# A change to a kernel

A Trainium2 kernel in Tile for eight cores. Each change is traced through the code before it is run; then its result is given, and at the end why.

## The inputs

From the reference program:

~~~python
D_MODEL = 1024
BATCH = 1
SEQ = 512
DEPTH = 1
HEAD_DIM = 64
NSA_HEADS = 8
NSA_KV_HEADS = 2
SWA_HEADS = 8
SWA_KV_HEADS = 2
N_HEADS = NSA_HEADS + SWA_HEADS
MIX_WIDTH = N_HEADS * HEAD_DIM
CMP_LEN = 32
CMP_STRIDE = 16
CMP_HIDDEN = 128
SEL_LEN = 64
N_SEL = 16
NSA_WINDOW = 512
NSA_Q_BLOCK = 64
SWA_WINDOW = 128
SWA_Q_BLOCK = 128
D_FF = 2816
CONV_W = 3
PLE_DIM = 256
RMS_EPS = 1e-6
NEG_INF = -1e30
FORCE_BONUS = 1e6
NSA_Q_W = NSA_HEADS * HEAD_DIM
NSA_KV_W = NSA_KV_HEADS * HEAD_DIM
NSA_GATE_W = 3 * NSA_HEADS
SWA_Q_W = SWA_HEADS * HEAD_DIM
SWA_KV_W = SWA_KV_HEADS * HEAD_DIM
IN_SPLITS = [NSA_Q_W] + [NSA_KV_W] * 6 + [NSA_GATE_W, SWA_Q_W, SWA_KV_W, SWA_KV_W]
IN_WIDTH = sum(IN_SPLITS)
IN_SPLIT_POINTS = [int(v) for v in np.cumsum(IN_SPLITS)[:-1]]
kernel_name = 'hybrid_nsa_swa_sink_convffn_block'
_drawn_inputs = setup_float32
def setup_float32(seed: int = 0) -> dict:
    key = jax.random.key(0)
    ks = jax.random.split(key, 24)
    f32 = jnp.float32
    L = DEPTH
    def nrm(k, shape, scale):
        return jax.random.normal(k, shape, f32) * scale
    def gain(k):
        return 1.0 + 0.02 * jax.random.normal(k, (L, D_MODEL), f32)
    return {
        'x': nrm(ks[0], (BATCH, SEQ, D_MODEL), 1.0),
        'p': nrm(ks[1], (DEPTH, BATCH, SEQ, PLE_DIM), 1.0),
        'attn_pre_g': gain(ks[2]),
        'w_in': nrm(ks[3], (L, D_MODEL, IN_WIDTH), D_MODEL ** -0.5),
        'cmp_pe_k': nrm(ks[4], (L, CMP_LEN, HEAD_DIM), 0.02),
        'cmp_w1_k': nrm(ks[5], (L, CMP_LEN * HEAD_DIM, CMP_HIDDEN), (CMP_LEN * HEAD_DIM) ** -0.5),
        'cmp_w2_k': nrm(ks[6], (L, CMP_HIDDEN, HEAD_DIM), CMP_HIDDEN ** -0.5),
        'cmp_pe_v': nrm(ks[7], (L, CMP_LEN, HEAD_DIM), 0.02),
        'cmp_w1_v': nrm(ks[8], (L, CMP_LEN * HEAD_DIM, CMP_HIDDEN), (CMP_LEN * HEAD_DIM) ** -0.5),
        'cmp_w2_v': nrm(ks[9], (L, CMP_HIDDEN, HEAD_DIM), CMP_HIDDEN ** -0.5),
        'sinks': nrm(ks[10], (L, SWA_HEADS), 1.0),
        'w_o': nrm(ks[11], (L, MIX_WIDTH, D_MODEL), MIX_WIDTH ** -0.5),
        'attn_post_g': gain(ks[12]),
        'mlp_pre_g': gain(ks[13]),
        'w_gate_up': nrm(ks[14], (L, D_MODEL, 2 * D_FF), D_MODEL ** -0.5),
        'conv_w': nrm(ks[15], (L, CONV_W, D_FF), CONV_W ** -0.5),
        'conv_b': nrm(ks[16], (L, D_FF), 0.01),
        'w_down': nrm(ks[17], (L, D_FF, D_MODEL), D_FF ** -0.5),
        'mlp_post_g': gain(ks[18]),
        'w_ple': nrm(ks[19], (L, PLE_DIM, D_MODEL), PLE_DIM ** -0.5),
        'w_ple_gate': nrm(ks[20], (L, D_MODEL, D_MODEL), D_MODEL ** -0.5),
    }
def setup_float32(seed=0):
    import zlib
    import numpy as np
    out = dict(_drawn_inputs(seed))
    spreads = {}
    factors = {'cmp_pe_k': 8.0,
     'cmp_pe_v': 6.058,
     'attn_post_g': 3.629,
     'mlp_pre_g': 3.42,
     'conv_b': 23.411,
     'mlp_post_g': 18.652}
    for name, (base, spread) in spreads.items():
        noise = np.random.default_rng([zlib.crc32(name.encode()), seed]).standard_normal(out[name].shape)
        drawn = base * np.exp(spread * noise) if base else spread * noise
        out[name] = __import__('jax').numpy.asarray(drawn.astype(out[name].dtype))
    for name, factor in factors.items():
        out[name] = (out[name] * factor).astype(out[name].dtype)
    return out
def setup_inputs():
    return {k: jnp.asarray(v).astype(jnp.bfloat16) for k, v in setup_float32(0).items()}
~~~

## The kernel

This version passes the check below. Parts that the changes do not touch are left out, as marked.

~~~python
import numpy as np
import concourse.bass as bass
from concourse import mybir
from concourse.libnrt import PhysicalAddress, get_dma_mask_from_physical, logical_to_physical_core_id
from concourse.kernels.custom_comms.subchip_allgather import plan
from concourse.kernels.custom_comms.operand import DstId, remote_transfer
BF = mybir.dt.bfloat16
F32 = mybir.dt.float32
ACT = mybir.ActivationFunctionType
ALU = mybir.AluOpType
AX = mybir.AxisListType
G8 = [list(range(8))]
EPS = 1e-6
NEG = -1e30
def input_shard_spec():
    return {}
def _slopes():
    s = np.exp2(-8.0 * (np.arange(16, dtype=np.float64) + 1.0) / 16)
    return np.stack([s[8:], s[:8]], axis=1).astype(np.float32)
def kernel(tc, ins, outs):
    nc = tc.nc
    out = outs[0]
    R = nc.partition_id()
# ... lines 24 to 29 left out
    with tc.sbuf_pool(name="const", bufs=1) as cp, \
         tc.sbuf_pool(name="work", bufs=2) as wp, \
         tc.psum_pool(name="ps", bufs=1) as pp:
        def sb(shape, dt, name, tag=None):
            return cp.tile(shape, dt, name=name, tag=tag or name)
        def mmps(name="mm"):
            return pp.tile([128, 512], F32, tag="mm", name=name, bufs=4)
        def tpps(name="tp"):
            return pp.tile([128, 1024], BF, tag="mm", name=name, bufs=4)
        def ops(name="o"):
            return pp.tile([128, 512], F32, tag="o", name=name, bufs=4)
        E = mybir.EngineType
        order = tc.manual_schedule(engines={E.PE, E.Activation, E.DVE, E.SP, E.Pool})
        order.__enter__()
        def gate(dma, ins):
            tc.add_manual_dep(dma.ins, ins.ins.name,
                              mybir.DependencyInfo(mybir.DependencyClass.Sync, mybir.DependencyReason.DATA), reason="load gate")
        epst = sb([128, 1], F32, "epst")
        nc.vector.memset(epst[:], EPS)
        dmy = sb([128, 1], F32, "dmy")
        def preload(func):
            nc.scalar.activation(dmy[:], epst[:], func)
        idb = sb([128, 128], BF, "idb")
        nc.gpsimd.memset(idb[:], 0.0)
        nc.gpsimd.affine_select(idb[:], idb[:], pattern=[[-1, 128]], base=0, channel_multiplier=1,
                                compare_op=ALU.not_equal, fill=1.0)
        idf = sb([128, 128], F32, "idf")
        nc.vector.tensor_copy(idf[:], idb[:])
        onesb = sb([128, 128], BF, "onesb")
        nc.vector.memset(onesb[:], 1.0)
        stage = sb([24, 128], BF, "stage")
        preload(ACT.Sqrt)
        xn = sb([128, 4, 1024], BF, "xn", "xnhall")
        nc.sync.dma_start(out=xn[:, 0, :], in_=x[0:128, :])
        stg0 = sb([8, 128], BF, "stg0")
        nc.scalar.dma_start(out=stg0[:], in_=ins["attn_pre_g"][0].rearrange("(c p) -> c p", p=128))
        for i, nm in enumerate(["attn_post_g", "mlp_pre_g", "mlp_post_g"]):
            nc.gpsimd.dma_start(out=stage[i * 8:(i + 1) * 8, :], in_=ins[nm][0].rearrange("(c p) -> c p", p=128))
        for i in range(1, 4):
            nc.sync.dma_start(out=xn[:, i, :], in_=x[i * 128:(i + 1) * 128, :])
        wkv = sb([128, 8, 128], BF, "wkv")
        nc.sync.dma_start(out=wkv[:, :, 0:64], in_=w_in[:, :, bass.ds(1024 + 128 * q4 - 512 * q2 + g64, 64)])
        nc.sync.dma_start(out=wkv[:, :, 64:128], in_=w_in[:, :, bass.ds(512 + 128 * q4 + 1048 * q2 + g64, 64)])
        wq = sb([128, 8, 128], BF, "wq")
        nc.sync.dma_start(out=wq[:, :, 0:64], in_=w_in[:, :, bass.ds(R * 64, 64)])
        nc.sync.dma_start(out=wq[:, :, 64:128], in_=w_in[:, :, bass.ds(1304 + R * 64, 64)])
        wgt = sb([128, 8, 3], BF, "wgt")
        nc.sync.dma_start(out=wgt[:], in_=w_in[:, :, bass.ds(1280 + R * 3, 3)])
        w1 = sb([128, 2, 32, 128], BF, "w1", "w1fall")
        w1d = [ins[nm][0].rearrange("(l d) h -> d l h", d=64) for nm in ("cmp_w1_k", "cmp_w1_v")]
        nc.sync.dma_start(out=w1[64:128, 0], in_=w1d[0])
        nc.sync.dma_start(out=w1[64:128, 1, 0:16], in_=w1d[1][:, 0:16])
        pes = sb([32, 128], BF, "pes")
        nc.gpsimd.dma_start(out=pes[:, 0:64], in_=ins["cmp_pe_k"][0])
        nc.gpsimd.dma_start(out=pes[:, 64:128], in_=ins["cmp_pe_v"][0])
        slp = sb([128, 2], F32, "slp")
        nc.gpsimd.dma_start(out=slp[:], in_=slopes_d[bass.ds(R, 1), :].to_broadcast([128, 2]))
        cst = sb([128, 1], BF, "cst")
        nc.gpsimd.dma_start(out=cst[:], in_=ins["sinks"][0:1, bass.ds(R, 1)].to_broadcast([128, 1]))
        wo = sb([128, 8, 1024], BF, "wo")
        wg = sb([128, 8, 704], BF, "wg")
        wgd = ins["w_gate_up"][0].rearrange("(c p) f -> p c f", p=128)
        wd = sb([128, 3, 1024], BF, "wd")
        wpl = sb([128, 2, 1024], BF, "wpl")
        kio = sb([128, 512], F32, "kio", "kmg")
        nc.gpsimd.iota(kio[:], pattern=[[1, 512]], base=-384, channel_multiplier=0, allow_small_or_imprecise_dtypes=True)
        pio = sb([128, 4], F32, "pio")
        nc.gpsimd.iota(pio[:], pattern=[[-128, 4]], base=0, channel_multiplier=1, allow_small_or_imprecise_dtypes=True)
        cio = sb([128, 4, 31], F32, "cio")
        nc.gpsimd.iota(cio[:], pattern=[[0, 4], [16, 31]], base=31, channel_multiplier=0, allow_small_or_imprecise_dtypes=True)
        mD = sb([128, 128], BF, "mD")
        nc.gpsimd.memset(mD[:], 0.0)
        nc.gpsimd.affine_select(mD[:], mD[:], pattern=[[1, 128]], base=0, channel_multiplier=-1, compare_op=ALU.is_ge, fill=NEG)
        mS = sb([128, 128], BF, "mS")
        nc.gpsimd.memset(mS[:], 0.0)
        nc.gpsimd.affine_select(mS[:], mS[:], pattern=[[-1, 128]], base=-1, channel_multiplier=1, compare_op=ALU.is_ge, fill=NEG)
        vld = sb([128, 4], F32, "vld")
        nc.gpsimd.memset(vld[:], 1.0)
        nc.gpsimd.affine_select(vld[:], vld[:], pattern=[[128, 4]], base=-31, channel_multiplier=1, compare_op=ALU.is_ge, fill=0.0)
        def warm(n):
            f = ops("warm")
            for _ in range(n):
                nc.tensor.matmul(f[:], lhsT=idb[:], rhs=idb[:].unsqueeze(1).to_broadcast([128, 4, 128]), start=True, stop=True)
        xt = sb([128, 8, 512], BF, "xt")
        ss = sb([128, 4], F32, "ss")
# ... lines 115 to 117 left out
        junk = wp.tile([128, 1024], BF, name="junk", bufs=1)
# ... lines 119 to 122 left out
        for i in range(4):
# ... lines 124 to 134 left out
            for c in range(nd, 8):
                nc.scalar.activation(xt[:, c, i * 128:(i + 1) * 128], tq[:, c * 128:(c + 1) * 128], ACT.Copy, scale=gn[:, c:c + 1])
        def proj(w):
            ps = mmps("prj")
            for c in range(8):
                nc.tensor.matmul(ps[:], lhsT=w[:, c, :], rhs=xt[:, c, :], start=(c == 0), stop=(c == 7))
            return ps
# ... lines 142 to 145 left out
        YP = ((0, 1), (2, 3), (4, 5), (6,), (7,))
# ... lines 147 to 149 left out
        sems = cc.sems
        kvps = ops("kvps")
        rps = ops("rps")
        for i in range(4):
            if i == 3:
                for t in range(4):
                    nc.tensor.matmul(rps[:, t * 128:(t + 1) * 128], lhsT=rr[:, t:t + 1].to_broadcast([128, 128]), rhs=idf[:], start=True, stop=True)
            for c in range(8):
                nc.tensor.matmul(kvps[:, i * 128:(i + 1) * 128], lhsT=wkv[:, c, :], rhs=xt[:, c, i * 128:(i + 1) * 128], start=(c == 0), stop=(c == 7))
        rbc = sb([128, 512], F32, "rbc")
        nc.scalar.copy(rbc[:], rps[:])
        preload(ACT.Exp)
        kv = sb([128, 512], BF, "kv")
        kvi = nc.vector.tensor_tensor(kv[:], kvps[:], rbc[:], op=ALU.mult)
        gate(nc.sync.dma_start(out=w1[64:128, 1, 16:32], in_=w1d[1][:, 16:32]), kvi)
        nc.sync.dma_start(out=wo[0:64], in_=ins["w_o"][0, 0:512].rearrange("(r d) f -> d r f", d=64))
        nc.sync.dma_start(out=wo[64:128], in_=ins["w_o"][0, 512:1024].rearrange("(r d) f -> d r f", d=64))
        sem = sems[0]
        for arm in tc.SwitchCoreId([mybir.EngineType.Pool], n=256):
            me = plan(4, arm.node_id_4 & 1)[arm.pa.phys]
            for w in me.writes[me.rank:] + me.writes[:me.rank]:
                pa = PhysicalAddress.from_phys(w.dst)
                cc.remote_dma_fused([remote_transfer(dst_ids=[DstId(rid=pa.rid, pnc=pa.pnc)], dma_engine_mask=0xffff,
                                                     remote_sem=sem.sem, src=kv[:], dst=kvg[:, me.rank, :])])
        cc.wait_inc(sem, 64, acquire=[kvg[:]])
        tN = sb([128, 512], F32, "tN", "tng")
        nc.vector.tensor_scalar(tN[:], kio[:], slp[:, 0:1], None, op0=ALU.mult)
        nc.gpsimd.affine_select(tN[:], tN[:], pattern=[[-1, 512]], base=384, channel_multiplier=1, compare_op=ALU.is_ge, fill=NEG)
        tS = sb([128, 256], F32, "tS")
        nc.vector.tensor_scalar(tS[:], kio[:, 256:512], slp[:, 1:2], None, op0=ALU.mult)
        nc.gpsimd.affine_select(tS[:], tS[:], pattern=[[-1, 256]], base=128, channel_multiplier=1, compare_op=ALU.is_ge, fill=NEG)
        nc.gpsimd.affine_select(tS[:], tS[:], pattern=[[1, 256]], base=-1, channel_multiplier=-1, compare_op=ALU.is_ge, fill=NEG)
        tC = sb([128, 4, 31], F32, "tC")
        nc.vector.tensor_scalar(tC[:], cio[:], slp[:, 0:1], None, op0=ALU.mult)
        nc.gpsimd.affine_select(tC[:], tC[:], pattern=[[128, 4], [-16, 31]], base=-31, channel_multiplier=1, compare_op=ALU.is_ge, fill=NEG)
        bN = sb([128, 4], F32, "bN")
        nc.vector.tensor_scalar(bN[:], pio[:], slp[:, 0:1], None, op0=ALU.mult)
        bS = sb([128, 2], F32, "bS")
        nc.vector.tensor_scalar(bS[:], pio[:, 0:2], slp[:, 1:2], None, op0=ALU.mult)
        w2 = sb([128, 2, 64], BF, "w2")
        nc.gpsimd.dma_start(out=w2[:, 0, :], in_=ins["cmp_w2_k"][0])
        nc.gpsimd.dma_start(out=w2[:, 1, :], in_=ins["cmp_w2_v"][0])
        xon = sb([64, 1024], BF, "xon")
        xsrc = x.rearrange("(t r a) d -> r a t d", t=4, r=8)
        pn = sb([64, 256], BF, "pn")
        psrc = ins["p"][0, 0].rearrange("(t r a) d -> r a t d", t=4, r=8)
        for t in range(4):
            nc.gpsimd.dma_start(out=xon[t::4, :], in_=xsrc[bass.ds(R, 1), :, t, :].rearrange("o a d -> (o a) d"))
            nc.gpsimd.dma_start(out=pn[t::4, :], in_=psrc[bass.ds(R, 1), :, t, :].rearrange("o a d -> (o a) d"))
        cvs = sb([4, 352], BF, "cvs")
        nc.gpsimd.dma_start(out=cvs[0:3, :], in_=ins["conv_w"][0, :, bass.ds(R * 352, 352)])
        nc.gpsimd.dma_start(out=cvs[3:4, :], in_=ins["conv_b"][0:1, bass.ds(R * 352, 352)])
        skq = sb([128, 2], F32, "skq")
        nc.vector.tensor_tensor(skq[:, 0:1], bS[:, 0:1], cst[:], op=ALU.add)
        nc.vector.tensor_scalar(skq[:, 1:2], skq[:, 0:1], -1.0, None, op0=ALU.mult)
        qT = sb([128, 512], BF, "qT")
        ps = proj(wq)
        nc.vector.scalar_tensor_tensor(qT[:], ps[:], 0.125, rbc[:], op0=ALU.mult, op1=ALU.mult)
        pep = tpps("pep")
        nc.tensor.transpose(pep[64:128, 0:32], pes[:, 0:64], idb[0:32, 0:32])
        nc.tensor.transpose(pep[64:128, 32:64], pes[:, 64:128], idb[0:32, 0:32])
        pe = sb([128, 2, 32], BF, "pe")
        nc.vector.tensor_copy(pe[64:128].rearrange("p j l -> p (j l)"), pep[64:128, 0:64])
        gtp = ops("gtp")
        for i in range(4):
            for c in range(8):
# ... lines 216 to 222 left out
        nmf = sb([128, 4, 4], F32, "nmf")
        nmb = sb([128, 4, 4], BF, "nmb")
        jb = wp.tile([128, 512], BF, name="jb", bufs=1)
# ... lines 226 to 232 left out
            nc.gpsimd.memset(a[:, 0:8], 0.0)
            ab.append(a)
        QK = {1: (qT[0:64], kvg[0:64, 2]), 2: (qT[0:64], kvg[0:64, 0]), 3: (qT[64:128], kvg[64:128, 2])}
        def pass1(ty, tiles=range(4)):
            q, k = QK[ty]
            mm0 = None
            for i in tiles:
                j0 = 0 if ty < 3 else max(i - 1, 0)
                n = (i + 1 - j0) * 128
                s = mmps("s")
                mm = nc.tensor.matmul(s[:, 0:n], lhsT=q[:, i * 128:(i + 1) * 128], rhs=k[:, j0 * 128:j0 * 128 + n], start=True, stop=True)
                mm0 = mm0 or mm
                tab = tN[:, 512 - n:512] if ty < 3 else tS[:, 256 - n:256]
                nc.vector.tensor_tensor_reduce(jb[:, 0:n], s[:, 0:n], tab, scale=-1.0, scalar=3e38 if ty < 3 else skq[:, 1:2],
                                               op0=ALU.add, op1=ALU.min, accum_out=nmf[:, ty, i:i + 1])
            if tiles[-1] == 3:
                nc.vector.tensor_copy(nmb[:, ty, :], nmf[:, ty, :])
            return mm0
        PT = {}
        def pass2(ty, ds=None):
            q, k = QK[ty]
            for d in ds or range(4 if ty < 3 else 2):
                st = mmps("st")
                nb = 4 - d
                n = nb * 128
                for j in range(nb):
                    nc.tensor.matmul(st[:, j * 128:(j + 1) * 128], lhsT=k[:, j * 128:(j + 1) * 128],
                                     rhs=q[:, (j + d) * 128:(j + d + 1) * 128], start=(j == 0), stop=False)
                msk = mD if d == 0 else (mS if ty == 3 else None)
                for j in range(nb):
                    nc.tensor.matmul(st[:, j * 128:(j + 1) * 128], lhsT=nmb[:, ty, j + d:j + d + 1].to_broadcast([128, 128]),
                                     rhs=idb[:], start=False, stop=(msk is None and j == nb - 1))
                if msk is not None:
                    for j in range(nb):
                        nc.tensor.matmul(st[:, j * 128:(j + 1) * 128], lhsT=idb[:], rhs=msk[:], start=False, stop=(j == nb - 1))
                pt = sb([128, 512], BF, f"pt{ty}{d}")
                nc.scalar.activation(pt[:, 0:n], st[:, 0:n], ACT.Exp, bias=(bN if ty < 3 else bS)[:, d:d + 1])
                PT[ty, d] = pt
        hp = ops("hp")
        hbias = sb([128, 2], F32, "hbias")
        def comp_bias(j):
            for l in range(32):
                nc.tensor.matmul(hp[:, 62 + j:63 + j], lhsT=w1[64:128, j, l, :], rhs=pe[64:128, j, l:l + 1], start=(l == 0), stop=(l == 31))
        def comp_hid(j):
            src = kvg[64:128, j].rearrange("p (n l) -> p n l", l=16)
            for l in range(32):
                rhs = src[:, 0:31, l] if l < 16 else src[:, 1:32, l - 16]
                nc.tensor.matmul(hp[:, j * 31:(j + 1) * 31], lhsT=w1[64:128, j, l, :], rhs=rhs, start=(l == 0), stop=(l == 31))
        def pv(ty, o, i):
            sl, vi = {1: (1, 0), 2: (2, 1), 3: (3, 2)}[ty]
            dd = range(i + 1) if ty < 3 else range(2 if i else 1)
            for d in dd:
                nc.tensor.matmul(o[:, i * 65:(i + 1) * 65], lhsT=PT[ty, d][:, (i - d) * 128:(i - d + 1) * 128],
                                 rhs=vn[:, i - d, vi, :], start=(d == 0), stop=(d == dd[-1]))
        def v4(o):
            return o[:, 0:260].rearrange("p (t e) -> p t e", t=4)
        onat = sb([128, 4, 128], BF, "onat")
        W = sb([128, 3, 4], F32, "W")
        acc = sb([128, 4, 64], F32, "acc")
        acc2 = sb([128, 4, 64], F32, "acc2")
        def weigh(ty, o, dst):
            nc.vector.reciprocal(W[:, ty, :], v4(o)[:, :, 64])
            nc.vector.tensor_tensor(W[:, ty, :], W[:, ty, :], gt[:, :, ty], op=ALU.mult)
            nc.vector.tensor_tensor(dst[:], v4(o)[:, :, 0:64], W[:, ty, :].unsqueeze(2).to_broadcast([128, 4, 64]), op=ALU.mult)
        comp_bias(0)
        warm(2)
        pass1(1)
        vtp = pp.tile([128, 1024], BF, tag="o", name="vtp", bufs=4)
        for i in range(4):
            nc.tensor.transpose(vtp[:, i * 128:(i + 1) * 128], kvg[:, 3, i * 128:(i + 1) * 128], idb[:])
        for i in range(4):
            nc.tensor.transpose(vtp[:, 512 + i * 64:512 + (i + 1) * 64], kvg[0:64, 1, i * 128:(i + 1) * 128], idb[0:64, 0:64])
        nc.scalar.copy(vn[:, :, 0::2, 0:64], vtp[:, 0:512].rearrange("p (t j d) -> p t j d", t=4, j=2))
        nc.scalar.copy(vn[:, :, 1, 0:64], vtp[:, 512:768].rearrange("p (t d) -> p t d", t=4))
        comp_hid(0)
        warm(2)
        pass1(3)
        warm(1)
        comp_bias(1)
        comp_hid(1)
        hid = sb([128, 2, 31], F32, "hid")
        h2_ = sb([128, 62], F32, "h2_")
        hb = sb([128, 62], BF, "hb")
        hidf = hid[:].rearrange("p j n -> p (j n)")
        pass2(1, (0, 1))
        pass1(2, (0,))
        nc.vector.tensor_copy(hbias[:], hp[:, 62:64])
        nc.vector.tensor_tensor(hid[:], hp[:, 0:62].rearrange("p (j n) -> p j n", j=2), hbias[:].unsqueeze(2).to_broadcast([128, 2, 31]), op=ALU.add)
        pass1(2, (1,))
        nc.vector.tensor_tensor(h2_[:], hidf, hidf, op=ALU.mult)
        pass2(1, (2, 3))
        pass1(2, (2,))
        nc.vector.tensor_scalar(h2_[:], h2_[:], 0.044715, 1.0, op0=ALU.mult, op1=ALU.add)
        nc.vector.tensor_tensor(h2_[:], h2_[:], hidf, op=ALU.mult)
        pass1(2, (3,))
        nc.scalar.activation(h2_[:], h2_[:], ACT.Tanh, scale=0.7978845608028654)
        nc.vector.scalar_tensor_tensor(hb[:], h2_[:], 1.0, hidf, op0=ALU.add, op1=ALU.mult)
        pass2(3)
        cps = ops("cps")
        nc.tensor.matmul(cps[0:64, 0:31], lhsT=w2[:, 0, :], rhs=hb[:, 0:31], start=True, stop=True)
        nc.tensor.matmul(cps[0:31, 64:128], lhsT=hb[:, 31:62], rhs=w2[:, 1, :], start=True, stop=True)
        kcT = sb([64, 31], BF, "kcT")
        nc.vector.tensor_scalar(kcT[:], cps[0:64, 0:31], 0.5, None, op0=ALU.mult)
        nc.vector.tensor_scalar(vc[:, 0:64], cps[0:31, 64:128], 0.5, None, op0=ALU.mult)
        pass2(2, (0, 1))
        cs = ops("cs")
        for i in range(4):
            nc.tensor.matmul(cs[:, i * 31:(i + 1) * 31], lhsT=qT[0:64, i * 128:(i + 1) * 128], rhs=kcT[:], start=True, stop=True)
        csf = sb([128, 4, 31], F32, "csf")
        nc.vector.tensor_tensor(csf[:], cs[:, 0:124].rearrange("p (t n) -> p t n", t=4), tC[:], op=ALU.add)
        nc.vector.tensor_reduce(nmf[:, 0, :], csf[:], axis=AX.X, op=ALU.max)
        nc.vector.tensor_tensor(csf[:], csf[:], nmf[:, 0, :].unsqueeze(2).to_broadcast([128, 4, 31]), op=ALU.subtract)
        cpb = sb([128, 4, 31], BF, "cpb")
        nc.scalar.activation(cpb[:], csf[:], ACT.Exp)
        esk = sb([128, 4], F32, "esk")
        nc.scalar.activation(esk[:], nmb[:, 3, :], ACT.Exp, bias=skq[:, 0:1])
        oS = ops("oS")
        for i in range(4):
            pv(1, oS, i)
        weigh(1, oS, acc)
        pass2(2, (2, 3))
        oX = ops("oX")
        for i in range(4):
            pv(3, oX, i)
        ctp = tpps("ctp")
        for i in range(4):
            nc.tensor.transpose(ctp[0:31, i * 128:(i + 1) * 128], cpb[:, i, :], idb[:])
        cpt = sb([31, 512], BF, "cpt")
        nc.scalar.copy(cpt[:], ctp[0:31, 0:512])
        nc.vector.tensor_tensor(esk[:], esk[:], v4(oX)[:, :, 64], op=ALU.add)
        nc.vector.reciprocal(esk[:], esk[:])
        nc.vector.tensor_tensor(onat[:, :, 64:128], v4(oX)[:, :, 0:64], esk[:].unsqueeze(2).to_broadcast([128, 4, 64]), op=ALU.mult)
        misc = tpps("misc")
        nc.tensor.transpose(misc[:, 0:24], stage[:], idb[0:24, 0:24])
        for k in range(3):
            n = 128 if k < 2 else 96
            nc.tensor.transpose(misc[0:n, 32 + 4 * k:36 + 4 * k], cvs[:, k * 128:k * 128 + n], idb[0:4, 0:4])
        for c in range(2):
            nc.tensor.transpose(misc[:, 64 + c * 64:128 + c * 64], pn[:, c * 128:(c + 1) * 128], idb[0:64, 0:64])
        for c in range(8):
            nc.tensor.transpose(misc[:, 256 + c * 64:320 + c * 64], xon[:, c * 128:(c + 1) * 128], idb[0:64, 0:64])
        oC = ops("oC")
        for i in range(4):
            nc.tensor.matmul(oC[:, i * 65:(i + 1) * 65], lhsT=cpt[:, i * 128:(i + 1) * 128], rhs=vc[:], start=True, stop=True)
        weigh(0, oC, acc2)
        nc.gpsimd.tensor_tensor(acc[:], acc[:], acc2[:], op=ALU.add)
        oW = ops("oW")
        for i in range(4):
            pv(2, oW, i)
        acc3 = sb([128, 4, 64], F32, "acc3")
        weigh(2, oW, acc3)
        nc.vector.tensor_tensor(onat[:, :, 0:64], acc3[:], acc[:], op=ALU.add)
        wf = mmps("wf")
        for _ in range(7):
            nc.tensor.matmul(wf[:], lhsT=idb[:], rhs=idb[:].unsqueeze(1).to_broadcast([128, 4, 128]), start=True, stop=True)
        cv = sb([128, 3, 4], F32, "cv")
        nc.scalar.copy(gn[:, 8:32], misc[:, 0:24])
        nc.scalar.copy(cv[:, 0:2].rearrange("p k j -> p (k j)"), misc[:, 32:40])
        nc.scalar.copy(cv[0:96, 2], misc[0:96, 40:44])
        pT = sb([128, 2, 64], BF, "pT")
        nc.scalar.copy(pT[:].rearrange("p c t -> p (c t)"), misc[:, 64:192])
        xo = sb([128, 512], BF, "xo")
        nc.scalar.copy(xo[:], misc[:, 256:768])
        sem = sems[1]
        inc = cc.remote_dma_broadcast_einops(og[:], onat[:], remote_sem=sem, rearrange="R (S a) t c -> S (a t) R c")
        cc.wait_inc(sem, inc, acquire=[og[:]])
        preload(ACT.Sqrt)
        def bc(r, n=8):
            return r[:].unsqueeze(1).to_broadcast([128, n, 64])
        def v3(t):
            return t.rearrange("p (c t) -> p c t", t=64)
        def gb(lo, n=8):
            return gn[:, lo:lo + n].unsqueeze(2).to_broadcast([128, n, 64])
        GG = sb([128, 8], F32, "GG")
        nc.gpsimd.tensor_tensor(GG[:], gn[:, 8:16], gn[:, 16:24], op=ALU.mult)
# ... lines 408 to 418 left out
        HS = (slice(0, 256), slice(256, 512))
        def tokmm(ps, w, rhs, nk):
            for c in range(8):
                for k in range(nk):
                    nc.tensor.matmul(ps[:, c * 64:(c + 1) * 64], lhsT=w[:, k, c * 128:(c + 1) * 128], rhs=rhs[:, k, :],
                                     start=(k == 0), stop=(k == nk - 1))
        def inv_rms(srcs, name, mid=None):
            sq = wp.tile([128, 512], BF, name="sq")
# ... lines 427 to 444 left out
        mgg = sb([128, 512], F32, "mgg", "kmg")
        def mk_mgg():
            for h in range(2):
                nc.vector.tensor_tensor(v3(mgg[:, HS[h]]), v3(mx[h][:, 0:256]), GG[:, 4 * h:4 * h + 4].unsqueeze(2).to_broadcast([128, 4, 64]), op=ALU.mult)
# ... lines 449 to 467 left out
        hv = [t[:].rearrange("p r (c t) -> p r c t", c=4) for t in hall]
        def gu(ps, col, m, cs):
            for c in cs:
                t = nc.tensor.matmul(ps[0:m, :], lhsT=wg[:, c, col:col + m], rhs=hv[c // 4][:, :, c % 4, :], start=(c == 0), stop=(c == 7))
            return t
        NF = (128, 128, 96)
        gk = []
        ges = []
        for k in range(3):
# ... lines 477 to 491 left out
            y = wp.tile([128, 512], F32, name="y")
# ... lines 493 to 495 left out
            ge = wp.tile([128, 512], F32, name="ge", bufs=3)
# ... lines 497 to 508 left out
        yb = sb([128, 8, 512], BF, "yb", "xnhall")
        def down(c, k):
            n = 128 if k < 2 else 96
            nc.tensor.matmul(ych[c][:], lhsT=wd[0:n, k, c * 128:(c + 1) * 128], rhs=aas[k][0:n, :], start=(k == 0), stop=(k == 2))
# ... lines 513 to 515 left out
        for c in range(8):
# ... lines 517 to 526 left out
            else:
                nc.scalar.copy(yb[:, c, :], ych[c][:])
            for p, cs_ in enumerate(YP):
                if cs_[-1] == c:
                    inc = cc.remote_dma_broadcast_einops(ytmp[p][:], yb[:, cs_[0]:c + 1, :], remote_sem=sems[5 + p], rearrange="R p c (S q) -> S p R c q")
        for p in range(5):
            cc.wait_inc(sems[5 + p], inc, acquire=[ytmp[p][:]])
        block.__exit__(None, None, None)
        preload(ACT.Sqrt)
        ep = ops("ep")
        tokmm(ep, wpl, pT, 2)
        eh = sb([128, 512], F32, "eh")
        nc.scalar.mul(eh[:], ep[:], 0.5)
        yp = [mmps(f"yp{h}") for h in range(2)]
        for p, cs_ in enumerate(YP):
            o = (cs_[0] % 4) * 64
            for r in range(8):
                nc.tensor.matmul(yp[cs_[0] // 4][:, o:o + 64 * len(cs_)], lhsT=idb[:], rhs=ytmp[p][:, r].rearrange("p c t -> p (c t)"),
                                 start=(cs_[0] % 4 == 0 and r == 0), stop=(cs_[-1] % 4 == 3 and r == 7))
        yg = sb([128, 512], F32, "yg")
        def mk_yg():
            for h in range(2):
                nc.vector.tensor_tensor(v3(yg[:, HS[h]]), v3(yp[h][:, 0:256]), gb(24 + 4 * h, 4), op=ALU.mult)
# ... lines 550 to 558 left out
        gp = [mmps(f"gp{h}") for h in range(2)]
        def gpm(h, k0):
            for k in range(k0, k0 + 4):
                for c in range(4):
                    nc.tensor.matmul(gp[h][:, c * 64:(c + 1) * 64], lhsT=wpg[:, k, (4 * h + c) * 128:(4 * h + c + 1) * 128],
                                     rhs=x2b[:, k * 64:(k + 1) * 64], start=(k == 0 and c == 0), stop=(k == 7 and c == 3))
# ... lines 565 to 571 left out
        od = out[0].rearrange("(t r a) (h f) -> h a t r f", t=4, r=8, h=2)
        with tc.collective(replica_groups=G8, shared_outs=[yb[:]], sems=2) as cc:
# ... lines 574 to 576 left out
            for h in range(2):
                s = HS[h]
                P = slice(h * 64, h * 64 + 64)
# ... lines 580 to 585 left out
                for arm in tc.SwitchCoreId([mybir.EngineType.Pool], n=256):
# ... lines 587 to 590 left out
                    cc.remote_dma_fused([remote_transfer(dst_ids=[DstId(rid=pa.rid, pnc=pa.pnc)], dma_engine_mask=mask,
                                                         remote_sem=sems[h].sem, src=fo[P, :], dst=yb[P, r, :])])
                    if h == 1 and r == 0:
                        for g in range(2):
                            cc.wait_inc(sems[g], 4 * 16 + 4 * 8, acquire=[yb[g * 64:g * 64 + 64]])
        for h in range(2):
            for t in range(4):
                (nc.sync if t % 2 else nc.scalar).dma_start(out=od[h, :, t], in_=yb[h * 64 + t:h * 64 + 64:4])
        order.__exit__(None, None, None)
~~~

## The check

Each version is built for the chip and then run in the instruction-level simulator with its race detector on. The run must end, and the outputs must be finite and agree with the reference within bounds. A version can fail by a data race, a semaphore race, a deadlock, NaN or inf, wrong values, a read of memory that it has not written, or a refusal by the build. The simulator fills memory that was never written with NaN and refuses most reads of bytes that still belong to an earlier tile. Tile gives a tile its slot at its first write; tiles of one tag take their slots in the order in which the code first writes them, while other ready work may be reordered; a deadlock over slots is found when the kernel is built.

## Change 1, to the kernel above

~~~diff
--- before.py
+++ after.py
@@ -57,6 +57,8 @@
         nc.vector.tensor_copy(idf[:], idb[:])
         onesb = sb([128, 128], BF, "onesb")
         nc.vector.memset(onesb[:], 1.0)
+        sel = sb([128, 16], BF, "sel")
+        nc.gpsimd.tensor_copy(sel[:], idb[:, bass.ds(R * 16, 16)])
         stage = sb([24, 128], BF, "stage")
         preload(ACT.Sqrt)
         xn = sb([128, 4, 1024], BF, "xn", "xnhall")
@@ -78,7 +80,6 @@
         w1 = sb([128, 2, 32, 128], BF, "w1", "w1fall")
         w1d = [ins[nm][0].rearrange("(l d) h -> d l h", d=64) for nm in ("cmp_w1_k", "cmp_w1_v")]
         nc.sync.dma_start(out=w1[64:128, 0], in_=w1d[0])
-        nc.sync.dma_start(out=w1[64:128, 1, 0:16], in_=w1d[1][:, 0:16])
         pes = sb([32, 128], BF, "pes")
         nc.gpsimd.dma_start(out=pes[:, 0:64], in_=ins["cmp_pe_k"][0])
         nc.gpsimd.dma_start(out=pes[:, 64:128], in_=ins["cmp_pe_v"][0])
@@ -86,6 +87,7 @@
         nc.gpsimd.dma_start(out=slp[:], in_=slopes_d[bass.ds(R, 1), :].to_broadcast([128, 2]))
         cst = sb([128, 1], BF, "cst")
         nc.gpsimd.dma_start(out=cst[:], in_=ins["sinks"][0:1, bass.ds(R, 1)].to_broadcast([128, 1]))
+        pn = sb([128, 4, 256], BF, "pn")
         wo = sb([128, 8, 1024], BF, "wo")
         wg = sb([128, 8, 704], BF, "wg")
         wgd = ins["w_gate_up"][0].rearrange("(c p) f -> p c f", p=128)
@@ -151,7 +153,7 @@
         kvps = ops("kvps")
         rps = ops("rps")
         for i in range(4):
-            if i == 3:
+            if i == 2:
                 for t in range(4):
                     nc.tensor.matmul(rps[:, t * 128:(t + 1) * 128], lhsT=rr[:, t:t + 1].to_broadcast([128, 128]), rhs=idf[:], start=True, stop=True)
             for c in range(8):
@@ -160,10 +162,7 @@
         nc.scalar.copy(rbc[:], rps[:])
         preload(ACT.Exp)
         kv = sb([128, 512], BF, "kv")
-        kvi = nc.vector.tensor_tensor(kv[:], kvps[:], rbc[:], op=ALU.mult)
-        gate(nc.sync.dma_start(out=w1[64:128, 1, 16:32], in_=w1d[1][:, 16:32]), kvi)
-        nc.sync.dma_start(out=wo[0:64], in_=ins["w_o"][0, 0:512].rearrange("(r d) f -> d r f", d=64))
-        nc.sync.dma_start(out=wo[64:128], in_=ins["w_o"][0, 512:1024].rearrange("(r d) f -> d r f", d=64))
+        nc.vector.tensor_tensor(kv[:], kvps[:], rbc[:], op=ALU.mult)
         sem = sems[0]
         for arm in tc.SwitchCoreId([mybir.EngineType.Pool], n=256):
             me = plan(4, arm.node_id_4 & 1)[arm.pa.phys]
@@ -189,19 +188,16 @@
         w2 = sb([128, 2, 64], BF, "w2")
         nc.gpsimd.dma_start(out=w2[:, 0, :], in_=ins["cmp_w2_k"][0])
         nc.gpsimd.dma_start(out=w2[:, 1, :], in_=ins["cmp_w2_v"][0])
-        xon = sb([64, 1024], BF, "xon")
-        xsrc = x.rearrange("(t r a) d -> r a t d", t=4, r=8)
-        pn = sb([64, 256], BF, "pn")
-        psrc = ins["p"][0, 0].rearrange("(t r a) d -> r a t d", t=4, r=8)
-        for t in range(4):
-            nc.gpsimd.dma_start(out=xon[t::4, :], in_=xsrc[bass.ds(R, 1), :, t, :].rearrange("o a d -> (o a) d"))
-            nc.gpsimd.dma_start(out=pn[t::4, :], in_=psrc[bass.ds(R, 1), :, t, :].rearrange("o a d -> (o a) d"))
         cvs = sb([4, 352], BF, "cvs")
         nc.gpsimd.dma_start(out=cvs[0:3, :], in_=ins["conv_w"][0, :, bass.ds(R * 352, 352)])
         nc.gpsimd.dma_start(out=cvs[3:4, :], in_=ins["conv_b"][0:1, bass.ds(R * 352, 352)])
         skq = sb([128, 2], F32, "skq")
         nc.vector.tensor_tensor(skq[:, 0:1], bS[:, 0:1], cst[:], op=ALU.add)
-        nc.vector.tensor_scalar(skq[:, 1:2], skq[:, 0:1], -1.0, None, op0=ALU.mult)
+        g_ = nc.vector.tensor_scalar(skq[:, 1:2], skq[:, 0:1], -1.0, None, op0=ALU.mult)
+        gate(nc.sync.dma_start(out=w1[64:128, 1], in_=w1d[1]), g_)
+        nc.sync.dma_start(out=wo[0:64], in_=ins["w_o"][0, 0:512].rearrange("(r d) f -> d r f", d=64))
+        nc.sync.dma_start(out=wo[64:128], in_=ins["w_o"][0, 512:1024].rearrange("(r d) f -> d r f", d=64))
+        nc.sync.dma_start(out=pn[:], in_=ins["p"][0, 0].rearrange("(t p) d -> p t d", t=4))
         qT = sb([128, 512], BF, "qT")
         ps = proj(wq)
         nc.vector.scalar_tensor_tensor(qT[:], ps[:], 0.125, rbc[:], op0=ALU.mult, op1=ALU.mult)
@@ -233,40 +229,49 @@
             nc.gpsimd.memset(a[:, 0:8], 0.0)
             ab.append(a)
         QK = {1: (qT[0:64], kvg[0:64, 2]), 2: (qT[0:64], kvg[0:64, 0]), 3: (qT[64:128], kvg[64:128, 2])}
-        def pass1(ty, tiles=range(4)):
+        def s_mm(ty, tiles, bank):
             q, k = QK[ty]
-            mm0 = None
+            off, res = 0, {}
             for i in tiles:
                 j0 = 0 if ty < 3 else max(i - 1, 0)
                 n = (i + 1 - j0) * 128
-                s = mmps("s")
-                mm = nc.tensor.matmul(s[:, 0:n], lhsT=q[:, i * 128:(i + 1) * 128], rhs=k[:, j0 * 128:j0 * 128 + n], start=True, stop=True)
-                mm0 = mm0 or mm
-                tab = tN[:, 512 - n:512] if ty < 3 else tS[:, 256 - n:256]
-                nc.vector.tensor_tensor_reduce(jb[:, 0:n], s[:, 0:n], tab, scale=-1.0, scalar=3e38 if ty < 3 else skq[:, 1:2],
-                                               op0=ALU.add, op1=ALU.min, accum_out=nmf[:, ty, i:i + 1])
-            if tiles[-1] == 3:
+                nc.tensor.matmul(bank[:, off:off + n], lhsT=q[:, i * 128:(i + 1) * 128], rhs=k[:, j0 * 128:j0 * 128 + n], start=True, stop=True)
+                res[i] = (bank, off, n)
+                off += n
+            return res
+        def s_max(ty, i, where):
+            bank, off, n = where
+            tab = tN[:, 512 - n:512] if ty < 3 else tS[:, 256 - n:256]
+            nc.vector.tensor_tensor_reduce(jb[:, 0:n], bank[:, off:off + n], tab, scale=-1.0, scalar=3e38 if ty < 3 else skq[:, 1:2],
+                                           op0=ALU.add, op1=ALU.min, accum_out=nmf[:, ty, i:i + 1])
+            if i == 3:
                 nc.vector.tensor_copy(nmb[:, ty, :], nmf[:, ty, :])
-            return mm0
         PT = {}
-        def pass2(ty, ds=None):
+        def pass2(ty, ds):
             q, k = QK[ty]
-            for d in ds or range(4 if ty < 3 else 2):
-                st = mmps("st")
-                nb = 4 - d
-                n = nb * 128
-                for j in range(nb):
-                    nc.tensor.matmul(st[:, j * 128:(j + 1) * 128], lhsT=k[:, j * 128:(j + 1) * 128],
-                                     rhs=q[:, (j + d) * 128:(j + d + 1) * 128], start=(j == 0), stop=False)
+            st = mmps("st")
+            off, pos = 0, {}
+            for d in ds:
+                pos[d] = off
+                off += 4 - d
+            for d in ds:
+                for j in range(4 - d):
+                    c = (pos[d] + j) * 128
+                    nc.tensor.matmul(st[:, c:c + 128], lhsT=k[:, j * 128:(j + 1) * 128], rhs=q[:, (j + d) * 128:(j + d + 1) * 128],
+                                     start=(c == 0), stop=False)
+            for d in ds:
                 msk = mD if d == 0 else (mS if ty == 3 else None)
-                for j in range(nb):
-                    nc.tensor.matmul(st[:, j * 128:(j + 1) * 128], lhsT=nmb[:, ty, j + d:j + d + 1].to_broadcast([128, 128]),
-                                     rhs=idb[:], start=False, stop=(msk is None and j == nb - 1))
                 if msk is not None:
-                    for j in range(nb):
-                        nc.tensor.matmul(st[:, j * 128:(j + 1) * 128], lhsT=idb[:], rhs=msk[:], start=False, stop=(j == nb - 1))
+                    nc.tensor.matmul(st[:, pos[d] * 128:(pos[d] + 4 - d) * 128], lhsT=idb[:],
+                                     rhs=msk[:].unsqueeze(1).to_broadcast([128, 4 - d, 128]), start=False, stop=False)
+                for j in range(4 - d):
+                    c = (pos[d] + j) * 128
+                    nc.tensor.matmul(st[:, c:c + 128], lhsT=nmb[:, ty, j + d:j + d + 1].to_broadcast([128, 128]), rhs=idb[:],
+                                     start=False, stop=(c == (off - 1) * 128))
+            for d in ds:
+                n = (4 - d) * 128
                 pt = sb([128, 512], BF, f"pt{ty}{d}")
-                nc.scalar.activation(pt[:, 0:n], st[:, 0:n], ACT.Exp, bias=(bN if ty < 3 else bS)[:, d:d + 1])
+                nc.scalar.activation(pt[:, 0:n], st[:, pos[d] * 128:pos[d] * 128 + n], ACT.Exp, bias=(bN if ty < 3 else bS)[:, d:d + 1])
                 PT[ty, d] = pt
         hp = ops("hp")
         hbias = sb([128, 2], F32, "hbias")
@@ -294,9 +299,17 @@
             nc.vector.reciprocal(W[:, ty, :], v4(o)[:, :, 64])
             nc.vector.tensor_tensor(W[:, ty, :], W[:, ty, :], gt[:, :, ty], op=ALU.mult)
             nc.vector.tensor_tensor(dst[:], v4(o)[:, :, 0:64], W[:, ty, :].unsqueeze(2).to_broadcast([128, 4, 64]), op=ALU.mult)
+        warm(3)
         comp_bias(0)
-        warm(2)
-        pass1(1)
+        bA, bB, bC = mmps("s"), mmps("s"), mmps("s")
+        xA, xB = ops("sx"), ops("sx")
+        S1 = s_mm(1, (0, 2), bA)
+        S3 = s_mm(3, (0, 1), xA)
+        S1.update(s_mm(1, (1,), bB))
+        S3.update(s_mm(3, (2, 3), xB))
+        S1.update(s_mm(1, (3,), bC))
+        for i in range(4):
+            s_max(1, i, S1[i])
         vtp = pp.tile([128, 1024], BF, tag="o", name="vtp", bufs=4)
         for i in range(4):
             nc.tensor.transpose(vtp[:, i * 128:(i + 1) * 128], kvg[:, 3, i * 128:(i + 1) * 128], idb[:])
@@ -304,37 +317,44 @@
             nc.tensor.transpose(vtp[:, 512 + i * 64:512 + (i + 1) * 64], kvg[0:64, 1, i * 128:(i + 1) * 128], idb[0:64, 0:64])
         nc.scalar.copy(vn[:, :, 0::2, 0:64], vtp[:, 0:512].rearrange("p (t j d) -> p t j d", t=4, j=2))
         nc.scalar.copy(vn[:, :, 1, 0:64], vtp[:, 512:768].rearrange("p (t d) -> p t d", t=4))
+        for i in range(4):
+            s_max(3, i, S3[i])
         comp_hid(0)
-        warm(2)
-        pass1(3)
-        warm(1)
+        wf = mmps("wf")
+        for _ in range(4):
+            nc.tensor.matmul(wf[:], lhsT=idb[:], rhs=idb[:].unsqueeze(1).to_broadcast([128, 4, 128]), start=True, stop=True)
+        pass2(1, (0,))
+        S2 = s_mm(2, (0, 2), mmps("s"))
+        pass2(1, (1,))
+        S2.update(s_mm(2, (1,), mmps("s")))
+        S2.update(s_mm(2, (3,), mmps("s")))
+        pass2(1, (2, 3))
+        pass2(3, (0,))
+        pass2(3, (1,))
         comp_bias(1)
         comp_hid(1)
         hid = sb([128, 2, 31], F32, "hid")
         h2_ = sb([128, 62], F32, "h2_")
         hb = sb([128, 62], BF, "hb")
         hidf = hid[:].rearrange("p j n -> p (j n)")
-        pass2(1, (0, 1))
-        pass1(2, (0,))
+        for i in range(4):
+            s_max(2, i, S2[i])
         nc.vector.tensor_copy(hbias[:], hp[:, 62:64])
         nc.vector.tensor_tensor(hid[:], hp[:, 0:62].rearrange("p (j n) -> p j n", j=2), hbias[:].unsqueeze(2).to_broadcast([128, 2, 31]), op=ALU.add)
-        pass1(2, (1,))
         nc.vector.tensor_tensor(h2_[:], hidf, hidf, op=ALU.mult)
-        pass2(1, (2, 3))
-        pass1(2, (2,))
         nc.vector.tensor_scalar(h2_[:], h2_[:], 0.044715, 1.0, op0=ALU.mult, op1=ALU.add)
         nc.vector.tensor_tensor(h2_[:], h2_[:], hidf, op=ALU.mult)
-        pass1(2, (3,))
         nc.scalar.activation(h2_[:], h2_[:], ACT.Tanh, scale=0.7978845608028654)
         nc.vector.scalar_tensor_tensor(hb[:], h2_[:], 1.0, hidf, op0=ALU.add, op1=ALU.mult)
-        pass2(3)
+        pass2(2, (0,))
+        pass2(2, (1,))
+        pass2(2, (2, 3))
         cps = ops("cps")
         nc.tensor.matmul(cps[0:64, 0:31], lhsT=w2[:, 0, :], rhs=hb[:, 0:31], start=True, stop=True)
         nc.tensor.matmul(cps[0:31, 64:128], lhsT=hb[:, 31:62], rhs=w2[:, 1, :], start=True, stop=True)
         kcT = sb([64, 31], BF, "kcT")
         nc.vector.tensor_scalar(kcT[:], cps[0:64, 0:31], 0.5, None, op0=ALU.mult)
         nc.vector.tensor_scalar(vc[:, 0:64], cps[0:31, 64:128], 0.5, None, op0=ALU.mult)
-        pass2(2, (0, 1))
         cs = ops("cs")
         for i in range(4):
             nc.tensor.matmul(cs[:, i * 31:(i + 1) * 31], lhsT=qT[0:64, i * 128:(i + 1) * 128], rhs=kcT[:], start=True, stop=True)
@@ -350,7 +370,6 @@
         for i in range(4):
             pv(1, oS, i)
         weigh(1, oS, acc)
-        pass2(2, (2, 3))
         oX = ops("oX")
         for i in range(4):
             pv(3, oX, i)
@@ -367,10 +386,6 @@
         for k in range(3):
             n = 128 if k < 2 else 96
             nc.tensor.transpose(misc[0:n, 32 + 4 * k:36 + 4 * k], cvs[:, k * 128:k * 128 + n], idb[0:4, 0:4])
-        for c in range(2):
-            nc.tensor.transpose(misc[:, 64 + c * 64:128 + c * 64], pn[:, c * 128:(c + 1) * 128], idb[0:64, 0:64])
-        for c in range(8):
-            nc.tensor.transpose(misc[:, 256 + c * 64:320 + c * 64], xon[:, c * 128:(c + 1) * 128], idb[0:64, 0:64])
         oC = ops("oC")
         for i in range(4):
             nc.tensor.matmul(oC[:, i * 65:(i + 1) * 65], lhsT=cpt[:, i * 128:(i + 1) * 128], rhs=vc[:], start=True, stop=True)
@@ -383,16 +398,26 @@
         weigh(2, oW, acc3)
         nc.vector.tensor_tensor(onat[:, :, 0:64], acc3[:], acc[:], op=ALU.add)
         wf = mmps("wf")
-        for _ in range(7):
+        for _ in range(4):
             nc.tensor.matmul(wf[:], lhsT=idb[:], rhs=idb[:].unsqueeze(1).to_broadcast([128, 4, 128]), start=True, stop=True)
+        own = mmps("own")
+        ow = own[:].rearrange("p (c a t) -> p c a t", c=8, t=4)
+        for c in range(8):
+            for t in range(4):
+                nc.tensor.matmul(ow[:, c, :, t], lhsT=xn[:, t, c * 128:(c + 1) * 128], rhs=sel[:], start=True, stop=True)
+        ownp = mmps("ownp")
+        ow = ownp[:, 0:128].rearrange("p (c a t) -> p c a t", c=2, t=4)
+        for c in range(2):
+            for t in range(4):
+                nc.tensor.matmul(ow[:, c, :, t], lhsT=pn[:, t, c * 128:(c + 1) * 128], rhs=sel[:], start=True, stop=True)
         cv = sb([128, 3, 4], F32, "cv")
         nc.scalar.copy(gn[:, 8:32], misc[:, 0:24])
         nc.scalar.copy(cv[:, 0:2].rearrange("p k j -> p (k j)"), misc[:, 32:40])
         nc.scalar.copy(cv[0:96, 2], misc[0:96, 40:44])
         pT = sb([128, 2, 64], BF, "pT")
-        nc.scalar.copy(pT[:].rearrange("p c t -> p (c t)"), misc[:, 64:192])
+        nc.scalar.copy(pT[:].rearrange("p c t -> p (c t)"), ownp[:, 0:128])
         xo = sb([128, 512], BF, "xo")
-        nc.scalar.copy(xo[:], misc[:, 256:768])
+        nc.scalar.copy(xo[:], own[:])
         sem = sems[1]
         inc = cc.remote_dma_broadcast_einops(og[:], onat[:], remote_sem=sem, rearrange="R (S a) t c -> S (a t) R c")
         cc.wait_inc(sem, inc, acquire=[og[:]])
@@ -536,7 +561,7 @@
         ep = ops("ep")
         tokmm(ep, wpl, pT, 2)
         eh = sb([128, 512], F32, "eh")
-        nc.scalar.mul(eh[:], ep[:], 0.5)
+        nc.vector.tensor_scalar(eh[:], ep[:], 0.5, None, op0=ALU.mult)
         yp = [mmps(f"yp{h}") for h in range(2)]
         for p, cs_ in enumerate(YP):
             o = (cs_[0] % 4) * 64
@@ -593,6 +618,7 @@
                     if h == 1 and r == 0:
                         for g in range(2):
                             cc.wait_inc(sems[g], 4 * 16 + 4 * 8, acquire=[yb[g * 64:g * 64 + 64]])
+        od = out[0].rearrange("(t r a) (h f) -> h a t r f", t=4, r=8, h=2)
         for h in range(2):
             for t in range(4):
                 (nc.sync if t % 2 else nc.scalar).dma_start(out=od[h, :, t], in_=yb[h * 64 + t:h * 64 + 64:4])
~~~

### Trace

1. The hunks in order.
   - New `sel` [128,16] BF, a Pool copy of `idb` at a column offset from `R`.
   - The early DMA of `w1[64:128, 1, 0:16]` goes.
   - `pn` becomes [128,4,256], declared earlier.
   - The `rps` matmuls move from `i == 3` to `i == 2`.
   - `kvi`, its gate, and the two `wo` loads leave their place.
   - `xon`, the old `pn` and their Pool DMAs go. `w1` half 1, `wo` and `pn` load on SP, gated on `g_`.
   - `pass1` becomes `s_mm` plus `s_max`; `pass2` packs several `d` into one bank.
   - Attention is reordered over tags "mm" and "o", four slots each.
   - Ten transposes into `misc` go. `own` and `ownp` (tag "mm") come from `xn`, `pn` and `sel`, and feed `xo` and `pT`.
   - `eh` moves from ScalarE to VectorE.
   - `od` is assigned again.

2. `sel`: `idb[:, bass.ds(R * 16, 16)]`. For R=0 the columns are 0..15, for R=3 they are 48..63, for R=7 they are 112..127, all inside 128. Both tiles are in SBUF, which Pool may read. `idb` is written just above by `memset` and `affine_select`, also on Pool. Pool already uses `R` in its DMA offsets. The Trainium skill's GPSIMD page warns that consecutive Pool instructions are no barrier between cores, but each core here reads only its own 16 partitions, and Tile supplies semaphores.

3. Is the replacement for `xon` the same data? The old row of `xon` was a*4+t, holding x row t*128+R*16+a. The new matmul uses `lhsT=xn[:, t, c*128:(c+1)*128]` and `rhs=sel[:]`: out[d,a] sums xn[p,t,c*128+d] over the one p equal to R*16+a. It lands at `ow[:, c, :, t]`, column c*64+a*4+t. Sample c=0,a=0,t=0: column 0. Middle c=3,a=5,t=2: 214. Last c=7,a=15,t=3: 511. The old transposes put the same element at c*64+(a*4+t). `pn` is (t p), so `ownp` agrees over 128 columns. One nonzero product per sum leaves the bf16 value exact.

4. Each matmul there has `start=True` and writes 16 columns of stride 4. It clears written-bits of the whole bank but no data, and nothing later accumulates in those banks, so earlier columns survive. All 512 and all 128 columns read are written.

5. Does `xn` still hold x at that point? Its writers shown are the four DMAs. `rbc` multiplies `kvps` and the q projection after the matmuls, which is how unnormalised x would be used; lines 124 to 134 are partly left out. Its tag "xnhall" is shared in the printed lines with `yb`, whose first write follows `down`. That write waits for PE's `own` reads, which come earlier in PE order and depend on no later work. Whether `hall` has this tag is in lines left out; `hv` iterates over several `hall` tiles used together by `gu`, and one slot could not hold them all. No printed line shows a conflict.

6. `rps` at `i == 2`: `rr` needs all four row statistics, and the `xt` work for every tile precedes this loop, so PE waits on nothing behind itself. `kvps` and `rps` are different banks.

7. The gate: `g_` depends on `bS` and `cst`, hence on `pio`, `slp` and `sinks`. The DVE instructions before it do not wait on Pool's collective wait: `tN`, `tS` and `tC` are written by DVE first and masked by Pool afterwards. SP therefore moves on. `w1[64:128, 1]` now loads in one DMA covering l = 0..31; its first readers are `comp_bias(1)` and `comp_hid(1)`. `pn` is loaded on SP under that name before `ownp`. Removing `kvi` leaves no printed user.

8. `s_mm` packing. ty 1: tiles 0 and 2 occupy 0:128 and 128:512 of `bA`; tile 1 has 0:256 of `bB`; tile 3 has 0:512 of `bC`. ty 3: tiles 0,1 fill 0:128 and 128:384 of `xA`; tiles 2,3 fill 0:256 and 256:512 of `xB`. No overflow. ty 1 uses rows 0:64 and ty 3 rows 64:128, now alternating. The skill's PSUM page says different row tiles may not write one bank at once. Here the alternating products go to distinct banks, "mm" against "o".

9. Can `s_max` read a bank under a PE write? `bA` is read only in code after both its writes, and Tile orders same-bank pairs of engines. `s_max` visits i=3 last, so the `nmb` copy sees all four columns of `nmf`.

10. `pass2` accumulation. For (2,3): pos = {2:0, 3:2}, off = 3. The first matmul at c=0 has `start=True`; c=128 and c=256 find clear bits and overwrite. No mask applies. `nmb` adds at 0, 128, 256, with stop at c=256. For (0,): four blocks, then one 512-column mask add with `mD` broadcast [128,4,128], then four `nmb` adds. For ty 3, d=1: 384 columns with `mS` over three blocks. Contributions equal the old ones. A broadcast moving operand of this shape is already in `warm`. The PT keys are (1,0..3), (3,0..1), (2,0..3), as `pv` needs.

11. Slots of "mm". First writes: bA, bB, bC, wf fill four. st(1,0), S2a, st(1,1) and S2b take the slots of bA, bB, bC and wf as these come free, S2c st(1,0)'s after its Exp. Now S2a, S2b, S2c wait for DVE, leaving one slot. st(1,2/3) takes it after st(1,1)'s Exp, then st(3,0), then st(3,1), each after the Exp before it. Does an Exp need `s_max(2)`? ACT has only the `vtp` copies and earlier Exps before it, and ty 3 needs `s_max(3)`, ahead of `s_max(2)` on DVE. The Tanh, which does need `s_max(2)`, follows all of them. No cycle.

12. Slots of "o": warm, hp, xA, xB; `vtp` takes the slot warm gives back. hp, xA and xB do not block it. `cps` comes after `hp` is read by the `hid` instructions, and DVE reaches those after `s_max(2)`. Late on "mm": misc, wf, own, ownp are four, and the copies that free three of them come before the next allocation.

13. hp: `comp_bias(1)` clears the bits in that bank after `comp_hid(0)` finished its group; columns 0:31 and 62 keep their data.

14. `eh`: VectorE reads one PSUM operand and writes SBUF fp32, legal. The second `od` repeats the first. Space: `xon` frees 2048 bytes, `pn` adds 1536, `sel` 32.

15. Weighing: no fault is met on the printed lines. The riskiest new access is the late read of `xn` under the shared tag; PE order and `yb`'s first write after `down` close it among the printed users. A smaller risk is a left-out use of a removed name. The forecast is a pass.

Verdict before the run: it passes the check (chance of passing: 83 in 100).

### Result

The version passed the check.

## Why change 1 passed

A near version produced NaN or inf:

~~~text
concourse.bass_interp.WorkerFailure: Worker process crashed during simulation: 1 (exit code 1)
Worker 1 raised bass_rust.NonfiniteError: dt.float32@st_1568_set:[[512, 128], [1, 512]]_acted has 11 nonfinite elements, 0.01678466796875%
~~~

From that version to this one:

~~~diff
--- before.py
+++ after.py
@@ -100,4 +100,10 @@
         cio = sb([128, 4, 31], F32, "cio")
         nc.gpsimd.iota(cio[:], pattern=[[0, 4], [16, 31]], base=31, channel_multiplier=0, allow_small_or_imprecise_dtypes=True)
+        mD = sb([128, 128], BF, "mD")
+        nc.gpsimd.memset(mD[:], 0.0)
+        nc.gpsimd.affine_select(mD[:], mD[:], pattern=[[1, 128]], base=0, channel_multiplier=-1, compare_op=ALU.is_ge, fill=NEG)
+        mS = sb([128, 128], BF, "mS")
+        nc.gpsimd.memset(mS[:], 0.0)
+        nc.gpsimd.affine_select(mS[:], mS[:], pattern=[[-1, 128]], base=-1, channel_multiplier=1, compare_op=ALU.is_ge, fill=NEG)
         vld = sb([128, 4], F32, "vld")
         nc.gpsimd.memset(vld[:], 1.0)
@@ -255,4 +261,8 @@
                                      start=(c == 0), stop=False)
             for d in ds:
+                msk = mD if d == 0 else (mS if ty == 3 else None)
+                if msk is not None:
+                    nc.tensor.matmul(st[:, pos[d] * 128:(pos[d] + 4 - d) * 128], lhsT=idb[:],
+                                     rhs=msk[:].unsqueeze(1).to_broadcast([128, 4 - d, 128]), start=False, stop=False)
                 for j in range(4 - d):
                     c = (pos[d] + j) * 128
@@ -263,9 +273,4 @@
                 pt = sb([128, 512], BF, f"pt{ty}{d}")
                 nc.scalar.activation(pt[:, 0:n], st[:, pos[d] * 128:pos[d] * 128 + n], ACT.Exp, bias=(bN if ty < 3 else bS)[:, d:d + 1])
-                p3 = pt[:, 0:n].rearrange("p (j q) -> p j q", q=128)
-                if d == 0:
-                    nc.gpsimd.affine_select(p3, p3, pattern=[[0, 4], [1, 128]], base=0, channel_multiplier=-1, compare_op=ALU.is_ge, fill=0.0)
-                elif ty == 3:
-                    nc.gpsimd.affine_select(p3, p3, pattern=[[0, 3], [-1, 128]], base=-1, channel_multiplier=1, compare_op=ALU.is_ge, fill=0.0)
                 PT[ty, d] = pt
         hp = ops("hp")
~~~

The place that broke in the near version was the Exp in `pass2`. `nmb` holds the negated row maximum over permitted keys only (for type 3 also over the sink, through `skq`), because `tN` and `tS` are masked with NEG. On the diagonal blocks (`d == 0`), a future key can therefore lie far above that maximum.

The change keeps `msk = mD if d == 0 else (mS if ty == 3 else None)` and adds it into `st` by an `idb` matmul before `nc.scalar.activation(..., ACT.Exp, ...)`. Forbidden scores are near -1e30 and Exp gives 0.

The near version had no mask matmul and zeroed `p3` with `affine_select` after Exp. Its message fits: `st` is named, marked `_acted`, and [128, 512] is the `d == 0` width. 11/65536 = 0.01678466796875 %.

The head is not named: the message gives a worker number, and no printed line ties that to a value of `R`. Likely it is type 3 at the largest slope, 2^-0.5. Key 127 against query 0 carries 0.7071 × 127 ≈ 89.8 from the bias alone, and fp32 exp overflows near 88.7. Type 1 or 2 slopes, at most 2^-4.5, add only about 5.6.

The deciding rule comes from the message: the activated values must already be finite, so a later zeroing is too late. That the scores need masking first follows from the code. The other accesses of change 1 passed in the simulator; no chip run is shown.

The trace in hindsight. The forecast was right. Step 10 came nearest: it traced the mask matmuls and found "Contributions equal the old ones", which holds. It did not ask what the mask prevents, namely Exp of future keys that the maximum excludes. Step 15 instead named "the late read of `xn`" as the riskiest access.

Step 7 is false in "Pool's collective wait": `cc.wait_inc` there has no `block_collective=True`, so by default it executes nothing and holds no engine; later uses of `kvg` on this core wait. Its conclusion about DVE stands. Step 1 is loose in "gated on `g_`": only the `w1` DMA is passed to `gate`, and the `wo` and `pn` loads come after it in SP's code order.

Steps 5, 6 and 12 rest partly on left-out lines: the tag of `hall`, the making of `rr`, and the "mm" allocations after the copies. The pass settles these doubts for the simulator.

To carry over. When masking is rearranged around an Exp whose row maximum covers only permitted keys, check that forbidden scores are masked before the Exp, and compute the largest unmasked exponent from the bias slopes.
